# A change to a kernel

A Trainium2 kernel in raw Bass. Each change is traced through the code before it is run; then its result is given, and at the end why.

## The inputs

From the reference program:

~~~python
D_MODEL = 1024
BATCH = 1
SEQ = 512
DEPTH = 1
DEC_BATCH = 1
DEC_SEQ = 32
PAST_LEN = 1024
CHUNK = 64
Q_BLOCK = 128
ML_CHUNK = CHUNK
ML_HEADS = 4
ML_DK = 128
ML_DV = 128
SC_W = 512
CONV_W = 3
DA_HEADS = 4
DA_DQK = 64
DA_DV = 2 * DA_DQK
BR_W = 512
N_BRANCH = 3
D_FF = 2816
EPS = 1e-6
SPLIT_SIZES = (ML_HEADS * ML_DK, ML_HEADS * ML_DK, ML_HEADS * ML_DV, ML_HEADS * ML_DV, ML_HEADS, ML_HEADS,
               SC_W, SC_W, SC_W,
               DA_HEADS * 2 * DA_DQK, DA_HEADS * 2 * DA_DQK, DA_HEADS * DA_DV,
               N_BRANCH * D_MODEL)
IN_WIDTH = sum(SPLIT_SIZES)
kernel_name = "hybrid_mlstm_shortconv_diffattn_stream_step"
_drawn_inputs = setup_inputs
def setup_inputs(seed: int = 0) -> dict:
    key = jax.random.key(seed)
    ks = jax.random.split(key, 24)
    nrm = jax.random.normal
    f = jnp.float32
    return {
        "x_prompt": nrm(ks[0], (BATCH, SEQ, D_MODEL), f),
        "x_sample": nrm(ks[1], (DEC_BATCH, DEC_SEQ, D_MODEL), f),
        "cache_k": nrm(ks[2], (DEPTH, DEC_BATCH, PAST_LEN, DA_HEADS, 2 * DA_DQK), f),
        "cache_v": nrm(ks[3], (DEPTH, DEC_BATCH, PAST_LEN, DA_HEADS, DA_DV), f),
        "state_C": 0.1 * nrm(ks[4], (DEPTH, DEC_BATCH, ML_HEADS, ML_DK, ML_DV), f),
        "state_n": 0.1 * nrm(ks[5], (DEPTH, DEC_BATCH, ML_HEADS, ML_DK), f),
        "state_m": 0.5 * nrm(ks[6], (DEPTH, DEC_BATCH, ML_HEADS), f),
        "state_conv": nrm(ks[7], (DEPTH, DEC_BATCH, CONV_W - 1, SC_W), f),
        "state_ffn": nrm(ks[8], (DEPTH, DEC_BATCH, CONV_W - 1, 2 * D_FF), f),
        "norm1": 1.0 + 0.02 * nrm(ks[9], (DEPTH, D_MODEL), f),
        "w_in": nrm(ks[10], (DEPTH, D_MODEL, IN_WIDTH), f) * D_MODEL ** -0.5,
        "b_if": jnp.stack([0.1 * nrm(ks[11], (DEPTH, ML_HEADS), f),
                           3.0 + 0.1 * nrm(ks[12], (DEPTH, ML_HEADS), f)], axis=1),
        "ml_norm": 1.0 + 0.02 * nrm(ks[13], (DEPTH, ML_HEADS, ML_DV), f),
        "w_sc_conv": nrm(ks[14], (DEPTH, CONV_W, SC_W), f) * CONV_W ** -0.5,
        "da_lambda": 0.1 * nrm(ks[15], (DEPTH, 4, DA_DQK), f),
        "da_norm": 1.0 + 0.02 * nrm(ks[16], (DEPTH, DA_DV), f),
        "w_branch": nrm(ks[17], (DEPTH, N_BRANCH, BR_W, D_MODEL), f) * BR_W ** -0.5,
        "w_out": nrm(ks[18], (DEPTH, D_MODEL, D_MODEL), f) * D_MODEL ** -0.5,
        "norm2": 1.0 + 0.02 * nrm(ks[19], (DEPTH, D_MODEL), f),
        "w_up": nrm(ks[20], (DEPTH, D_MODEL, 2 * D_FF), f) * D_MODEL ** -0.5,
        "w_fconv": nrm(ks[21], (DEPTH, CONV_W, 2 * D_FF), f) * CONV_W ** -0.5,
        "w_down": nrm(ks[22], (DEPTH, D_FF, D_MODEL), f) * D_FF ** -0.5,
        "norm_f": 1.0 + 0.02 * nrm(ks[23], (D_MODEL,), f),
    }
def setup_inputs(seed=0):
    import zlib
    import numpy as np
    out = dict(_drawn_inputs(seed))
    spreads = {}
    factors = {'state_n': 3.988,
     'state_m': 3.271,
     'ml_norm': 8.0,
     'da_norm': 7.165,
     'norm2': 2.753,
     'norm_f': 2.909}
    for name, (base, spread) in spreads.items():
        noise = np.random.default_rng([zlib.crc32(name.encode()), seed]).standard_normal(out[name].shape)
        drawn = base * np.exp(spread * noise) if base else spread * noise
        out[name] = __import__('jax').numpy.asarray(drawn.astype(out[name].dtype))
    for name, factor in factors.items():
        out[name] = (out[name] * factor).astype(out[name].dtype)
    return out
~~~

## The kernel

This version passes the check below. Parts that the changes do not touch are left out, as marked.

~~~python
import concourse.bass as bass
from concourse import mybir
from contextlib import ExitStack
F32 = mybir.dt.float32
F32R = mybir.dt.float32r
ALU = mybir.AluOpType
ACT = mybir.ActivationFunctionType
AX = mybir.AxisListType
P = 128
DM = 1024
KD = DM // P
TP, TS, PAST = 512, 32, 1024
S0 = TP
T = S0 + TS
HALF = T // 2
CUT = HALF - TS
TW = T + 4
TILES = [(0, P), (P, P), (2 * P, P), (3 * P, P), (S0, TS)]
H = 4
BW = 512
DFF = 2816
JF = DFF // P
JU = 2 * JF
EPS = 1e-6
LAM_INIT = 0.2
NEG = -1e30
KQ = 4
UNIT = KQ * P
NRAW, NSPLIT = 4, 5
AHEAD = NSPLIT - 1
W_IN_AT = dict(mq=0, mk=512, mv=1024, mo=1536, sb=2056, sc=2568, sx=3080, dq=3592, dk=4104, dv=4616)
GATES_AT, BRANCH_AT = 2048, 5128
ML_ORDER = (4, 0, 1, 2, 3)
X_ORDER = (4, 0, 1, 2, 3)
A11, A12, A22, S1, S2, S3, S4 = range(7)
LEFT = {1: A11, 2: A12, 3: S4, 4: A22, 5: S1, 6: S2, 7: S3}
T_SLOT = {5: 0, 6: 1, 7: 2, 4: 3}
QUARTER = {1: (0, 0), 2: (1, 0), 3: (1, 1)}
A21 = S4
LEFT_AT = {S1: KD + 1, S2: KD + 2, S3: KD + 3, S4: KD + 4}
def streaming_encoder_step(nc, x_prompt, x_sample, cache_k, cache_v, state_C, state_n, state_m, state_conv,
# ... lines 42 to 45 left out
    ORDER, block_of = [], {}
    def add(kind, *a):
        block_of[(kind, *a)] = len(block_of)
        ORDER.append((kind, a, block_of[(kind, *a)]))
    def unit(kind, *a):
        ORDER.append((kind, a, None))
    def prod(pair, *ws):
        for w in ws:
            add("p", pair, w)
    def tok(pair, i):
        name, jj = pair
        if i < 2:
            add("tok", (name, 2 * jj + i))
        else:
            add("tokS", pair)
# ... lines 61 to 87 left out
    clock, due = [0], []
    def at_time(time, *step):
        due.append((time, len(due), step))
    def tick(amount):
        clock[0] += amount
        for x in sorted(due):
            if x[0] <= clock[0]:
                due.remove(x)
                unit(*x[2])
    at_time(1, "left", 3)
    at_time(2, "rows", 2)
    for u in range(5):
        t0 = 32 + 9 * u
        for dt, sub in ((0, "lw"), (1, "s"), (1, "w"), (2, "qi"), (2, "pt"), (2, "kw"), (4, "n"), (5, "rd"), (6, "sq"),
                        (6, "c"), (6, "rr"), (7, "hn"), (8.9, "h"), (10, "hm")):
            at_time(t0 + dt, "ml", sub, u)
        if ML_ORDER[u] >= 3:
            at_time(t0 + 10, "ml", "out", u)
# ... lines 106 to 116 left out
    def put(pair, w):
        prod(pair, w)
        if w == 3:
            c = clock[0] + 1
            for dt, name, sub in ((1, "mo", "tanh"), (2, "mo", "y"), (3, "mo", "hi"), (3, "mo", "lo"), (1, "gt", "tanh"),
                                  (1, "sx", "u0"), (2, "sx", "w0"), (3, "sx", "u1"), (4, "sx", "w1"),
                                  (4, "sx", "c0"), (6, "sx", "c1"), (1, "sb", "y"), (3, "sb", "hi"), (5, "sb", "lo")):
                if pair[0][:2] == name:
                    at_time(c + dt, "post", pair, sub)
        tick(1)
    def project(pair, i, banks, order):
        br, j = int(pair[0][2]), 2 * pair[1] + i
        assert br < 2 or not [x for x in due if x[2][0] == "at"]
        pr_banks[("pr", br, j)] = (banks, order)
        add("pr", br, j)
        if br == 2:
            at_time(clock[0] + 3, "mg", j)
        tick(2)
# ... lines 135 to 172 left out
    last = pairs[-1]
# ... lines 174 to 198 left out
    def n_of(pair, w):
        return block_of[("p", pair, w)]
    BY_DVE = {"small", "xT", "gtr", "pr", "wo", "up", "dn", "state"}
    drained, count = {}, {"act": 0, "dve": 0}
    merged_at = {q: max(n_of(q, 5), n_of(q, 7)) for q in pairs}
    for kind, a, n in ORDER:
# ... lines 205 to 221 left out
        if kind in ("tok", "tokS") and a[0][0] == "mk":
            early[0] += 1
            return (4 + early[0] % 4,)
        if kind in ("tok", "tokS", "gtr"):
# ... lines 226 to 235 left out
    for kind, a, n in ORDER:
# ... lines 237 to 267 left out
    for kind, a, n in ORDER:
# ... lines 269 to 285 left out
    def u_of(pair, w):
        return first_unit[n_of(pair, w)]
# ... lines 288 to 304 left out
    def tmp_user(key, sem_name, value, row=None, rows=1):
        if row is None:
            row = 2 * pair_turn[0]
            pair_turn[0] ^= 1
        tmp_row[key] = row
        tmp_before[key] = [holder[r] for r in range(row, row + rows) if holder[r]]
        for r in range(row, row + rows):
            holder[r] = (sem_name, value)
    n_y = n_x = 0
    y_no = {}
    for kind, a, n in ORDER:
        if kind in ("wo", "dn"):
# ... lines 317 to 342 left out
    with ctx:
        def sem(name):
            return ctx.enter_context(nc.semaphore(name))
        def up32(n):
            return (n + 31) // 32 * 32
        top = [up32(nc.sbuf_base)]
        def place(name, shape, at=None, dt=F32):
            size = 4
            for n in shape[1:]:
                size *= n
            here = top[0] if at is None else at
            if at is None:
                top[0] += up32(size)
                assert top[0] <= nc.sbuf_top, top[0] - nc.sbuf_top
            return nc.alloc_sbuf_tensor_at(name, shape, dt, offset=here)
        def span(floats):
            at = top[0]
            top[0] += up32(4 * floats)
            return at
        D = ctx.enter_context(nc.psum_tensor("D", [P, 4, 512], F32))
        X = ctx.enter_context(nc.psum_tensor("X", [P, 4, 512], F32))
# ... lines 364 to 366 left out
        T_AT = span(4 * UNIT)
        tw = place("tw", [P, 4, UNIT], T_AT)
        raw_if = place("raw_if", [P, KD, 2 * H])
        A_AT = span(14 * KQ * HALF)
        a_h = place("a_h", [P, 7, KQ, HALF], A_AT, F32R)
        a_l = place("a_l", [P, 7, KQ, HALF], A_AT + 28 * KQ * HALF, F32R)
        a_f = place("a_f", [P, 7, KQ, HALF], A_AT + 28 * KQ * HALF)
        ident_r = place("ident", [P, P], dt=F32R)
        mean_r = place("mean_w", [P, P], dt=F32R)
        causal = place("causal", [P, P], dt=F32R)
        ident, mean_w = ident_r[:].bitcast(F32), mean_r[:].bitcast(F32)
        sel = place("sel", [H, H])
        vec = place("vec", [P, 41])
        hist = place("hist", [P, 2, JU])
        fcw = place("fcw", [P, 3, JU])
        conv_last = place("conv_last", [P, 2, 2, 4])
        b_i, b_f, m_s = place("b_i", [H, 1]), place("b_f", [H, 1]), place("m_s", [H, 1])
        neg_lam = place("neg_lam", [P, 1])
        lam_e = place("lam_e", [P, 2])
        m_half = place("m_half", [P, 1])
# ... lines 387 to 396 left out
        TMP_AT = span(4 * TW)
        tmp = place("tmp", [P, 4, TW], TMP_AT)
        B_AT = top[0]
        def at(offset, name, shape, dt=F32):
            size = 4
            for n in shape[1:]:
                size *= n
            assert B_AT + offset + size <= nc.sbuf_top, (name, B_AT + offset + size - nc.sbuf_top)
            return place(name, shape, B_AT + offset, dt)
# ... lines 406 to 415 left out
        rows_t = at(71840, "rows", [H, 8, T])
        row = {nm: rows_t[:, i, :] for i, nm in enumerate(("lf", "ig", "cum", "m", "u", "g", "inter", "em"))}
        mkT = at(0, "mkT", [P, 4, T])
        mk_tok = at(8704, "mk_tok", [P, 5, H, P])
        mv_tok = at(18944, "mv_tok", [P, 5, H, P + 1])
        f_tmp = at(29280, "f_tmp", [P, 2, T])
        ui = at(33632, "ui", [H, 2, T])
        row["u"], row["inter"] = ui[:, 0, :], ui[:, 1, :]
        C_p = at(40032, "C_p", [P, H, P + 1])
        C_s = at(42112, "C_s", [P, H, P + 1])
        mqT = at(44192, "mqT", [P, 4, T])
        dkT = at(52896, "dkT", [P, 4, T])
        dv_tok = at(61600, "dv_tok", [P, 5, H, P])
        dqT = at(71840, "dqT", [P, 4, T])
# ... lines 430 to 454 left out
        H_AT = A_AT
        h_h = place("h_h", [P, KD, T], H_AT, F32R)
        h_l = place("h_l", [P, KD, T], H_AT + 4 * KD * T, F32R)
        X_AT = H_AT + 8 * KD * T
        xT = place("xT", [P, KD, T], X_AT)
        REST_AT = X_AT + 4 * KD * T
# ... lines 461 to 464 left out
        GG_AT = TMP_AT + 8 * TW
# ... lines 466 to 471 left out
        Y_AT = H_AT + 2 * up32(4 * T)
# ... lines 473 to 478 left out
        x_spill = nc.dram_tensor("x_spill", [P, KD, T], F32).ap()
        sems = {}
        for nm in (
# ... lines 482 to 485 left out
                "sq_x rs_x rs_sum sq_done sq_added norm_mm rs_ready diag_ready rstd_mm rstd_ready "
                "hh_act hl_dve "
                "rows_act rows_dve  "
                "ml_lw ml_scores ml_w ml_qi ml_pt ml_kw ml_num ml_c ml_rd ml_ssq ml_rr ml_hn ml_ht ml_hm "
                "ck_tr ck_dve ck_act "
                "at_s at_mx at_exp at_wd at_tr at_wt at_o at_sq at_rr at_on at_ot at_yc "
                "vec_ready lam_dve lam_act mask_ready "
                "tanh_done y_v y_h y_split yc_split "
                "x_used u_ready cu_ready conv_kept "
                "merged_added merged_v merged_h merged_split "
                "hist_ready acc_ready conv_done th_ready silu_done g_ready gh_ready gl_ready "
                "y_tr y_copied y_dve y_act "
                "cst_ready out_k out_v out_m out_C state_out y_out "
# ... lines 499 to 502 left out
        S = sems
        def wait_drained(eng, n):
            e, v = drained[n]
            eng.wait_ge(S[e + "_drained"], v)
        def wait_pair(eng, pair):
            wait_drained(eng, n_of(pair, 4))
            wait_drained(eng, n_of(pair, 3))
        def wait_tmp_free(eng, key):
            for name, v in tmp_before[key]:
                eng.wait_ge(S[name], v)
        def tmp_of(key):
            return tmp[:, tmp_row[key], 0:T]
        def tmp_pair(key):
            return tmp[:, tmp_row[key]:tmp_row[key] + 2, 0:T]
        def bank(i):
            return (D if i < 4 else X)[:, i % 4, :]
        def banks(n):
            if len(banks_of[n]) == 1:
                return bank(banks_of[n][0])
            lo = banks_of[n][0]
            return (D if lo < 4 else X)[:, lo % 4:lo % 4 + 2, :]
        def dbuf(n):
            return banks(n)[:, :, 0:HALF]
        def chain_bank(pair, w):
            i = pair_banks[pair][{2: 1, 5: 2, 3: 2}.get(w, 0)]
            return bank(i)[:, 0:HALF]
        def dst_of(pair, blk, half):
            name, jj = pair
            cols = slice(HALF * half, HALF * half + HALF)
            full = {"mq": mqT, "dk": dkT, "dq": dqT, "sc": scb}.get(name)
            if full is not None:
                return full[:, 2 * jj + blk, cols]
            if name in ("mv", "dv"):
                return f_tmp[:, blk, cols]
            return tmp[:, tmp_row[pair] + blk, cols]
        def scale_of(pair):
            return 64 ** -0.5 if pair[0] == "dq" else 1.0
        def two(ap):
            return ap.rearrange("p (a b) -> p a b", a=2)
        def gapped(row, dense):
            for cols, wide in ((slice(0, CUT), T), (slice(CUT, HALF), TW)):
                yield two(row[:, 0:wide])[:, :, cols], dense[:, :, cols]
        def src_tok(name, j):
            return {"mk": mkT[:, j, :], "mv": f_tmp[:, j % 2, :], "dk": dkT[:, j, :], "dv": f_tmp[:, j % 2, :]}[name]
        def slot_of(item):
            k = {"dn": (8, 8, 6)[item[2]] if item[0] == "dn" else 0}.get(item[0], KQ)
            width = P if item[0] == "dn" else 2 * P
            return raw[:, ITEMS.index(item) % NRAW, 0:k * width].rearrange("p (k f) -> p k f", k=k)
        def quarter(pair, k, blk):
            return slot_of((pair, k))[:, :, P * blk:P * blk + P]
        def t_view(pair, w):
            return tw[:, T_SLOT[w], :].rearrange("p (k f) -> p k f", k=KQ)
        def whole_view(g):
            what, k0, m, c0 = UNITS[g]
            if what in pair_no:
                return quarter(what, *QUARTER[k0]) if k0 in QUARTER else t_view(what, k0)
            return slot_of(what)[:, k0:k0 + m, c0:c0 + P]
        def split_view(w, g):
            m, f = UNITS[g][2], P if g else 36
            return w[:, g % NSPLIT, 0:m * f].rearrange("p (k f) -> p k f", k=m)
        def wait_item(eng, item):
            i = ITEMS.index(item)
            eng.wait_ge(raw_in[i % NRAW], 16 * (i // NRAW + 1))
        def wait_whole(eng, g):
            what, w = UNITS[g][0:2]
            if g == 0:
                eng.wait_ge(S["if_in"], 16)
            elif what not in pair_no:
                wait_item(eng, what)
            elif w in QUARTER:
                wait_item(eng, (what, QUARTER[w][0]))
            else:
                eng.wait_ge(S["t_ready"], t_no[(what, w)] + 1)
        def wait_split_slot(eng, g):
            if g >= NSPLIT:
                name, v = unit_used[g - NSPLIT]
                eng.wait_ge(S[name], v)
        def wait_item_read(eng, item):
            if item[0] in pair_no:
                q, k = item
                eng.wait_ge(S["wl_ready"], max(u_of(q, w) for w in ((1,), (2, 3))[k]) + 1)
                eng.wait_ge(S["t_ready"], max(t_no[(q, w)] for w in ((5, 6, 7), (4, 7))[k]) + 1)
            else:
                eng.wait_ge(S["wl_ready"], item_last[item] + 1)
        def left_of(x, k):
            return x[:, A11:A21 + 1:A21, k] if k < KQ else x[:, A12:A22 + 1, k - KQ]
        def units(n):
            return range(first_unit[n], first_unit.get(n + 1, len(UNITS)))
# ... lines 591 to 595 left out
            def small(dst, src):
                sp.dma_start(dst, src).then_inc(S["small_in"], 16)
# ... lines 598 to 640 left out
        def _(pool):
            g = nc.gpsimd
            chain = [0]
            def link(ins):
                chain[0] += 1
                ins.then_inc(S["pool_chain"], 1)
                pool.wait_ge(S["pool_chain"], chain[0])
            link(g.memset(ident, 0.0))
            g.affine_select(out=ident_r[:], in_=ident_r[:], compare_op=ALU.not_equal, fill=1.0, base=0,
                            pattern=[[-1, P]], channel_multiplier=1).then_inc(S["const_ready"], 1)
            g.memset(mean_w, 1.0 / DM).then_inc(S["const_ready"], 1)
            link(g.memset(causal[:].bitcast(F32), 0.0))
            g.affine_select(out=causal[:], in_=causal[:], compare_op=ALU.is_ge, fill=NEG, base=0,
                            pattern=[[1, P]], channel_multiplier=-1).then_inc(S["const_ready"], 1)
            g.memset(m_half[:], -0.5).then_inc(S["const_ready"], 1)
            g.memset(ssx[:], 1.0).then_inc(S["const_ready"], 1)
            g.memset(C_p[:], 0.0).then_inc(S["const_ready"], 1)
            link(g.memset(sel[:], 0.0))
            g.affine_select(out=sel[:], in_=sel[:], compare_op=ALU.not_equal, fill=1.0, base=0,
                            pattern=[[-1, H]], channel_multiplier=1).then_inc(S["const_ready"], 1)
            def rstd_small(x, scale, out, done):
                link(g.tensor_scalar(x, x, 1.0 / P, EPS, ALU.mult, ALU.add))
                link(g.tensor_tensor(x, x, m_half[0:x.shape[0], 0:1].to_broadcast(list(x.shape)), ALU.pow))
                g.tensor_tensor(out, x, scale, ALU.mult).then_inc(S[done], 1)
            def low_g(j):
                pool.wait_ge(S["gh_ready"], j + 1)
                g.tensor_tensor(g_l[:, j, :], acc[0][:, j % 2, 0:T], g_h[:, j, :].bitcast(F32), ALU.subtract)\
                    .then_inc(S["gl_ready"], 1)
# ... lines 669 to 671 left out
            for kind, a, n in ORDER:
                if kind == "xT":
                    c, L = a[0], TILES[a[0]][1]
                    pool.wait_ge(S["sq_x"], X_ORDER.index(c) + 1)
                    s = ssx[0:L, c:c + 1]
                    link(g.tensor_scalar(s, s, 1.0 / DM, EPS, ALU.mult, ALU.add))
                    g.tensor_tensor(s, s, m_half[0:L, 0:1], ALU.pow).then_inc(S["rs_x"], 1)
                elif kind in ("wo", "dn") and a[0] < KD - 1:
                    r = {"wo": 1, "dn": 2}[kind]
# ... lines 681 to 691 left out
                elif kind == "ml" and a[0] == "kw":
                    u, c = a[1], ML_ORDER[a[1]]
                    L = TILES[c][1]
                    pool.wait_ge(S["ml_w"], u + 1)
                    if u >= 1:
                        pool.wait_ge(S["ml_num"], u)
                    wait_drained(pool, block_of[("tokS", ("mk", 1))])
                    g.tensor_tensor(kw[0:L], mk_tok[0:L, c], w_ml[0:L, :, L - 1:L].to_broadcast([L, H, P]),
                                    ALU.mult).then_inc(S["ml_kw"], 1)
# ... lines 701 to 721 left out
                elif kind == "gtr":
                    pool.wait_ge(S["rows_dve"], 5)
                    pool.dma_start(p_m[0, 0].unsqueeze(1), row["m"][:, TP - 1:TP],
                                   allow_slow_non_contiguous=True).then_inc(S["out_m"], 16)
                    pool.dma_start(s_m[0, 0].unsqueeze(1), row["m"][:, T - 1:T],
                                   allow_slow_non_contiguous=True).then_inc(S["out_m"], 16)
                elif kind == "post" and a[1] in ("u0", "u1"):
                    j = 2 * a[0][1] + int(a[1][1])
# ... lines 730 to 732 left out
                elif kind == "mg":
                    j = a[0]
                    pool.wait_ge(S["out_v"], 64)
                    pool.wait_ge(S["merged_h"], j + 1)
                    g.tensor_tensor(mg_l[:, j, :], merged[:, j, :], mg_h[:, j, :].bitcast(F32), ALU.subtract).then_inc(S["merged_split"], 1)
                elif kind == "at" and a[0] == "rr":
                    u = a[1]
                    pool.wait_ge(S["at_sq"], u + 1)
                    rstd_small(assq[:, u % 2:u % 2 + 1], rsum[:, u % 4, 0:1], arr[:, u % 2:u % 2 + 1], "at_rr")
                elif kind == "sample" and a == ("ex", 0):
                    pool.wait_ge(S["out_C"], 64)
                    link(g.memset(late_half[:], 0.0))
                    link(g.memset(late_half[0:1, 0:64], NEG))
                    g.memset(late_half[64:65, 0:64], NEG).then_inc(S["mask_ready"], 1)
                    pool.wait_ge(S["mask_ready"], 1)
                elif kind == "at" and a[0] == "yc":
                    u = a[1]
# ... lines 750 to 756 left out
                        yh, yl = (y[:, h, P * i:P * i + P] for y in (yc_h, yc_l))
                    link(g.tensor_copy(yh, src))
                    g.tensor_tensor(yl, src, yh.bitcast(F32), ALU.subtract).then_inc(S["yc_split"], 1)
                elif kind == "left" and a[0] == 3:
                    pool.wait_ge(S["al_ready"], LEFT_AT[S4])
                    g.memset(mv_tok[:, :, :, P:P + 1], 1.0).then_inc(S["const_ready"], 1)
                elif kind == "norm" and a[0]:
                    pool.wait_ge(S["rs_sum"], a[0])
                    g.tensor_tensor(ssx[:], ssx[:], m_half[:].to_broadcast([P, 5]), ALU.pow)\
                        .then_inc(S["rs_ready"], 1)
                elif kind == "up":
                    j, part = a
                    jj = j + JF * part
# ... lines 770 to 790 left out
        def _(act):
            sc = nc.scalar
            chain = [0]
            def link(ins):
                chain[0] += 1
                ins.then_inc(S["act_chain"], 1)
                act.wait_ge(S["act_chain"], chain[0])
            act.dma_start(x_s[0:TS, :], x_sample[0]).then_inc(S["xs_in"], 16)
            act.wait_ge(S["const_ready"], 7)
            sc.activation(kap[:], m_half[:], ACT.Square)
            for i, c in enumerate(X_ORDER):
                L = TILES[c][1]
                act.wait_ge(x_in[c] if c < 4 else S["xs_in"], 16)
                if i >= 1:
                    act.wait_ge(S["sq_x"], i)
                sc.activation(tmp[0:L].rearrange("p a b -> p (a b)")[:, 0:DM],
                              x_t[:, c, :] if c < 4 else x_s[0:TS, :], ACT.Square, accum_out=ssx[0:L, c:c + 1]).then_inc(S["sq_x"], 1)
            def late(dst, src):
                act.dma_start(dst, src, allow_slow_non_contiguous=True).then_inc(S["late_in"], 16)
            late(b_i[:], b_if[0, 0].unsqueeze(1))
            late(b_f[:], b_if[0, 1].unsqueeze(1))
# ... lines 812 to 815 left out
            def split(g):
                wait_whole(act, g)
                wait_split_slot(act, g)
                if g == 0:
                    act.wait_ge(S["gates_zeroed"], 1)
                    for at_col, col in ((0, 0), (32, H)):
                        last = sc.activation(split_view(w_h, 0)[:, :, at_col:at_col + H], raw_if[:, :, col:col + H],
                                             ACT.Copy)
                    last.then_inc(S["wh_ready"], 1)
                else:
                    sc.activation(split_view(w_h, g), whole_view(g), ACT.Copy).then_inc(S["wh_ready"], 1)
            def high_left(q):
                act.wait_ge(S["s_ready"], LEFT_AT[q] - KD)
                sc.activation(a_h[:, q], f_x[:, 0:KQ, 0:HALF] if q == S4 else a_f[:, q], ACT.Copy)\
                    .then_inc(S["ah_ready"], 1)
            def high_g(j):
                act.wait_ge(S["g_ready"], j + 1)
                sc.activation(g_h[:, j, :], acc[0][:, j % 2, 0:T], ACT.Copy).then_inc(S["gh_ready"], 1)
            def square_block(r, j, n):
                wait_drained(act, n)
                wait_tmp_free(act, ("sq", r, j))
                sc.activation(tmp_of(("sq", r, j)), xT[:, j, :], ACT.Square).then_inc(S["sq_done"], 1)
            for kind, a, n in ORDER:
# ... lines 839 to 959 left out
                elif kind == "rows" and a[0] == 0:
                    wait_drained(act, block_of[("if",)])
                    link(sc.activation(row["g"], row["lf"], ACT.Abs))
                    link(sc.activation(row["g"], row["g"], ACT.Exp, scale=-1.0))
                    sc.activation(row["g"], row["g"], ACT.Ln, bias=1.0).then_inc(S["rows_act"], 1)
                elif kind == "rows" and a[0] == 2:
                    act.wait_ge(S["rows_dve"], 6)
                    sc.activation(row["em"], row["m"], ACT.Exp, scale=-1.0)
                    sc.activation(row["inter"][:, 0:P], row["u"][:, 0:P], ACT.Exp)
                    for col, L in TILES[1:4]:
                        sc.activation(row["inter"][:, col:col + L], row["u"][:, col:col + L], ACT.Exp,
                                      bias=row["m"][:, col - 1:col])
                    sc.activation(row["inter"][:, S0:T], row["u"][:, S0:T], ACT.Exp, bias=m_s[:])\
                        .then_inc(S["rows_act"], 2)
                elif kind == "ml" and a[0] in ("w", "sq", "hm"):
                    sub, u = a
                    c = ML_ORDER[u]
                    col, L = TILES[c]
                    if sub == "w":
                        act.wait_ge(S["ml_lw"], u + 1)
                        wait_drained(act, block_of[("gtr", 0)])
                        if u >= 1:
                            act.wait_ge(S["ml_pt"], u)
# ... lines 983 to 1005 left out
                elif kind == "ck":
                    act.wait_ge(S["ck_tr"], a[0] + 1)
                    sc.activation(ckT[:, 2 * a[0] + 1, :].rearrange("p (a b) -> p a b", a=2), X[:, 2:4, :],
                                  ACT.Copy).then_inc(S["ck_act"], 1)
                    if a[0] == 1:
                        act.dma_start(cv[:], cache_v[0, 0].rearrange("(b p) h d -> p b (h d)", p=P))\
# ... lines 1012 to 1077 left out
        def _(dve):
            v = nc.vector
            chain = [0]
            def link(ins):
                chain[0] += 1
                ins.then_inc(S["dve_chain"], 1)
                dve.wait_ge(S["dve_chain"], chain[0])
# ... lines 1085 to 1119 left out
            def low_left(q):
                dve.wait_ge(S["ah_ready"], LEFT_AT[q])
                v.tensor_tensor(a_l[:, q], f_x[:, 0:KQ, 0:HALF] if q == S4 else a_f[:, q], a_h[:, q].bitcast(F32),
                                ALU.subtract).then_inc(S["al_ready"], 1)
            def sum_left(out, x, y, op):
                v.tensor_tensor(out, x, y, op).then_inc(S["s_ready"], 1)
            def combine(u, p0, p1):
                s = psum_p[:, u % 2, :]
                dve.wait_ge(S["at_exp"], u + 2)
                if u == 0:
                    dve.wait_ge(S["lam_dve"], 3)
                link(v.reciprocal(rsum[:, u % 4, :], s))
                link(v.scalar_tensor_tensor(out=kap[:], in0=s[:, 0:1], scalar=rsum[:, u % 4, 1:2], in1=neg_lam[:],
                                            op0=ALU.mult, op1=ALU.mult))
                v.scalar_tensor_tensor(out=p0, in0=p1, scalar=kap[:], in1=p0, op0=ALU.mult, op1=ALU.add)\
                    .then_inc(S["at_wd"], 1)
            for kind, a, n in ORDER:
                B = banks(n) if n is not None and kind != "p" else None
# ... lines 1138 to 1145 left out
                    v.tensor_copy(vec[:], B[:, 0, 0:41]).then_inc(S["vec_ready"], 1)
# ... lines 1147 to 1160 left out
                    v.tensor_tensor(neg_lam[:], neg_lam[:], lam_e[:, 0:1], ALU.subtract).then_inc(S["lam_dve"], 1)
# ... lines 1162 to 1176 left out
                    def low(j):
                        dve.wait_ge(S["ah_ready"], j + 1)
                        v.tensor_tensor(left_of(a_l, j), two(f_x[:, j, :]), left_of(a_h, j).bitcast(F32), ALU.subtract)\
                            .then_inc(S["al_ready"], 1)
# ... lines 1181 to 1210 left out
                elif kind in ("norm", "mean"):
                    r = 2 if kind == "mean" else a[0]
                    M = X[:, 0:2] if r == 1 else dbuf(block_of[("dn", KD - 2)])
# ... lines 1214 to 1250 left out
                elif kind == "rows" and a[0] == 0:
                    wait_drained(dve, block_of[("xT", X_ORDER[-1])])
                    link(v.memset(row["em"], 1.0))
                    for col, _ in TILES:
                        last = v.memset(row["em"][:, col:col + 1], 0.0)
                    last.then_inc(S["rows_dve"], 1)
                elif kind == "rows" and a[0] == 1:
                    dve.wait_ge(S["rows_act"], 1)
                    wait_drained(dve, block_of[("if",)])
                    dve.wait_ge(S["rows_dve"], 1)
                    v.scalar_tensor_tensor(out=row["lf"], in0=row["lf"], scalar=0.0, in1=row["g"], op0=ALU.min,
                                           op1=ALU.subtract).then_inc(S["rows_dve"], 1)
                    dve.wait_ge(S["rows_dve"], 2)
                    v.tensor_tensor_scan(row["cum"], row["em"], row["lf"], 0.0, ALU.mult, ALU.add)
                    v.tensor_tensor_scan(row["m"][:, 0:TP], row["lf"][:, 0:TP], row["ig"][:, 0:TP], 0.0,
                                         ALU.add, ALU.max).then_inc(S["rows_dve"], 2)
                    v.tensor_tensor_scan(row["m"][:, S0:T], row["lf"][:, S0:T], row["ig"][:, S0:T], m_s[:],
                                         ALU.add, ALU.max).then_inc(S["rows_dve"], 1)
                    dve.wait_ge(S["rows_dve"], 5)
                    v.tensor_tensor(row["g"], row["ig"], row["cum"], ALU.subtract)
                    v.tensor_tensor(row["u"], row["cum"], row["m"], ALU.subtract).then_inc(S["rows_dve"], 1)
                elif kind == "gtr":
                    dve.wait_ge(S["dense_done"], n + 1)
                    for t, s in ((gT, 0), (emT, 1)):
                        v.tensor_copy(t[:, 0:4, :], B[:, 32 * s:32 * s + 16].rearrange("p (c h) -> p c h", c=4))
                        last = v.tensor_copy(t[0:TS, 4, :], B[0:TS, 32 * s + 16:32 * s + 20])
                    last.then_inc(S["dve_drained"], 1)
                elif kind == "ml" and a[0] in ("qi", "pt", "rd", "c", "hn"):
# ... lines 1279 to 1281 left out
                    C = C_p if c < 4 else C_s
                    num = X[0:L, 0:2, 0:2 * (P + 1)].rearrange("p a (b e) -> p a b e", b=2)
                    if sub == "qi":
# ... lines 1285 to 1288 left out
                        v.tensor_tensor(qi[:, :, 0:L], mqT[:, :, col:col + L], inter[:, :, 0:L], ALU.mult)
                        v.tensor_copy(il[:], inter[:, :, L - 1]).then_inc(S["ml_qi"], 1)
                    elif sub == "pt":
                        dve.wait_ge(S["ml_w"], u + 1)
# ... lines 1293 to 1453 left out
        def _(pe):
# ... lines 1455 to 1488 left out
                def k_tile(n, g, k, kx):
                    wh, wl = split_view(w_h, g), split_view(w_l, g)
                    for i, (w, x) in enumerate(((wh, a_h), (wh, a_l), (wl, a_h))):
                        for half in range(2):
                            last = t.matmul(banks(n)[0:w.shape[2], half, 0:HALF], w[:, k, :], left_of(x, kx)[:, half, :],
                                            start=kx == 0 and i == 0, stop=kx == KD - 1 and i == 2)
                    return last
# ... lines 1496 to 1509 left out
            def strassen_product(n, q, w):
                g, left = first_unit[n], LEFT[w]
                pe.wait_ge(S["wl_ready"], g + 1)
                if q == pairs[0] and left in LEFT_AT:
                    pe.wait_ge(S["al_ready"], LEFT_AT[left])
                wh, wl, out = split_view(w_h, g), split_view(w_l, g), chain_bank(q, w)
                for k in range(KQ):
                    for i, (wt, x) in enumerate(((wh, a_h), (wh, a_l), (wl, a_h))):
                        last = t.matmul(out, wt[:, k, :], x[:, left, k, :], start=w in (1, 2, 5) and k == i == 0,
                                        stop=k == KQ - 1 and i == 2, skip_group_check=True)
                last.then_inc(S["dense_done"], 1)
            def wait_h():
                def wait(k):
                    if KD - 3 <= k < KD - 1:
                        mean_square(1, k - (KD - 3), X[:, k - (KD - 3), 0:5])
                    pe.wait_ge(S["hl_dve"], k + 1)
                return wait
            def mean_square(r, part, out):
                pe.wait_ge(S[("sq_added", "sq_done")[part]], (KD - 1 + part) * r)
                src = tmp_of(("sq", r, KD - 1)) if part else ssum[r][:]
                for c, (col, L) in enumerate(TILES):
                    last = t.matmul(out[0:L, c:c + 1], src[:, col:col + L], mean_w[:, 0:1], start=True, stop=True)
                last.then_inc(S["norm_mm"], 1)
            def spread_rstd(out, before, tiles):
                for i, c in enumerate(tiles):
                    L = TILES[c][1]
                    pe.wait_ge(S["diag_ready"], before + i + 1)
                    last = t.matmul(out[:, c // 4, P * (c % 4):P * (c % 4) + L], mean_w[0:L, :],
                                    diag[0:L, c, 0:L], start=True, stop=True)
                return last
            def turn_over(times, out=X[:, 3, 2 * P:3 * P]):
                for _ in range(times):
                    t.matmul(out, ident, mean_w, start=True, stop=True)
            pe.wait_ge(S["const_ready"], 2)
            turn_over(6)
            for kind, a, n in ORDER:
                if n is not None:
                    for m in waits_of[n]:
                        wait_drained(pe, m)
                B = banks(n) if n is not None and kind != "p" else None
# ... lines 1550 to 1553 left out
                    t.transpose(B[:, 1, 0:66], small_c[0:66, 0, :], ident[0:66, 0:66])
                    t.transpose(B[:, 1, 66:132], small_c[0:66, 1, :], ident[0:66, 0:66])\
                        .then_inc(S["dense_done"], 1)
                elif kind == "xT":
                    c, L = a[0], TILES[a[0]][1]
                    if c == X_ORDER[0]:
                        pe.wait_ge(S["const_ready"], 7)
                    pe.wait_ge(x_in[c] if c < 4 else S["xs_in"], 16)
                    src = x_t[:, c, :] if c < 4 else x_s[0:TS, :]
                    for j in range(KD):
                        last = t.transpose(B[:, j // 4, P * (j % 4):P * (j % 4) + L], src[:, P * j:P * j + P],
                                           ident[0:L, 0:L])
                    last.then_inc(S["dense_done"], 1)
                    turn_over((0, 0, 2, 3, 0)[X_ORDER.index(c)])
                elif kind == "rstd":
                    turn_over(4)
                    spread_rstd(B, 0, X_ORDER).then_inc(S["dense_done"], 1)
                    for m in waits_of[block_of[("if",)]]:
                        wait_drained(pe, m)
                    turn_over(10, banks(block_of[("if",)])[:, 0, 0:P])
                elif kind == "norm":
                    if a[0] == 2:
                        mean_square(2, 1, banks(block_of[("dn", KD - 2)])[:, 1, 0:5])
                elif kind == "mean":
                    wait_drained(pe, block_of[("dn", KD - 2)])
                    mean_square(2, 0, banks(block_of[("dn", KD - 2)])[:, 0, 0:5])
                elif kind == "mk" and a[0] == 0:
# ... lines 1581 to 1601 left out
                elif kind in ("tok", "tokS"):
                    name, j = a[0]
                    if kind == "tok":
                        if name == "mk":
                            wait_drained(pe, block_of[("mk", j)])
                        else:
                            wait_pair(pe, (name, j // 2))
# ... lines 1609 to 1614 left out
                elif kind == "gtr":
                    pe.wait_ge(S["rows_act"], 2)
                    for s, nm in enumerate(("g", "em")):
                        for c, (col, L) in enumerate(TILES):
                            last = t.transpose(B[0:L, 32 * s + H * c:32 * s + H * c + H], row[nm][:, col:col + L], ident[0:H, 0:H])
                    last.then_inc(S["dense_done"], 1)
                elif kind == "ml" and a[0] in ("lw", "s", "n", "h"):
# ... lines 1622 to 1624 left out
                    C = C_p if c < 4 else C_s
                    hs = range(H)
                    if sub == "lw":
                        if u == 0:
                            wait_pair(pe, ("mq", 1))
                            pe.wait_ge(S["rows_act"], 3)
                            for i in range(4, 8):
                                wait_drained(pe, last_user[i])
                        else:
                            pe.wait_ge(S["ml_c"], u)
                        lw = X[:, 0, :].rearrange("p (h t) -> p h t", h=H)[:, :, 0:L]
                        t.matmul(lw[0:L], ident_r[0:L, 0:L], causal[0:L, 0:L].unsqueeze(1).to_broadcast([L, H, L]),
                                 start=True, stop=False, skip_group_check=True)
                        for h in hs:
                            last = t.matmul(X[0:L, 0, P * h:P * h + L], sel[:, h:h + 1].to_broadcast([H, L]), row["u"][:, col:col + L],
                                     start=False, stop=True, skip_group_check=True)
                        last.then_inc(S["ml_lw"], 1)
                    elif sub == "s":
                        for h in hs:
                            t.matmul(X[:, 2, P * h:P * h + L], sel[:, h:h + 1].to_broadcast([H, P]), row["inter"][:, col:col + L],
                                     start=True, stop=True)
                        for h in hs:
                            last = t.matmul(X[0:L, 1, P * h:P * h + L], mkT[:, h, col:col + L],
                                            mqT[:, h, col:col + L], start=True, stop=True)
                        last.then_inc(S["ml_scores"], 1)
                    elif sub == "n":
                        if u >= 1:
                            pe.wait_ge(S["ml_hm"], u)
                        pe.wait_ge(S["ml_pt"], u + 1)
                        pe.wait_ge(S["ml_qi"], u + 1)
                        pe.wait_ge(S["ml_kw"], u + 1)
                        if u == 0:
                            wait_drained(pe, block_of[("tokS", ("mv", 1))])
                            pe.wait_ge(S["const_ready"], 8)
                        for h in hs:
                            o = X[0:L, h // 2, 129 * (h % 2):129 * (h % 2) + 129]
                            t.matmul(o, qi[:, h, 0:L], C[:, h, :], start=True, stop=False)
                            t.matmul(o, p_ml[0:L, h, 0:L], mv_tok[0:L, c, h, :], start=False, stop=True)
                        for h in hs:
                            last = t.matmul(X[:, 2 + h // 2, 129 * (h % 2):129 * (h % 2) + 129], kw[0:L, h, :],
# ... lines 1665 to 1771 left out
_INS = ["x_prompt", "x_sample", "cache_k", "cache_v", "state_C", "state_n", "state_m", "state_conv", "state_ffn",
        "norm1", "w_in", "b_if", "ml_norm", "w_sc_conv", "da_lambda", "da_norm", "w_branch", "w_out", "norm2",
        "w_up", "w_fconv", "w_down", "norm_f"]
_OUTS = [(1, TP, DM), (1, TS, DM),
# ... lines 1776 to 1779 left out
def kernel(**inputs):
# ... lines 1781 to 1785 left out
    for name in _INS:
        a = _np.ascontiguousarray(inputs[name])
        arrays[f"in_{name}"] = a
        args.append(nc.dram_tensor(f"in_{name}", a.shape, mybir.dt.from_np(a.dtype), kind="ExternalInput").ap())
    for i, shape in enumerate(_OUTS):
        args.append(nc.dram_tensor(f"out_{i}", shape, F32, kind="ExternalOutput").ap())
# ... lines 1792 to 1795 left out
~~~

## The check

Each version is built for the chip and then run in the instruction-level simulator with its race detector on. The run must end, and the outputs must be finite and agree with the reference within bounds. A version can fail by a data race, a semaphore race, a deadlock, NaN or inf, wrong values, a read of memory that it has not written, or a refusal by the build. The simulator fills memory that was never written with NaN and refuses most reads of bytes that still belong to an earlier tile.

## Change 1, to the kernel above

~~~diff
--- before.py
+++ after.py
@@ -96,6 +96,7 @@
                 unit(*x[2])
     at_time(1, "left", 3)
     at_time(2, "rows", 2)
+    at_time(5, "rows", 3)
     for u in range(5):
         t0 = 32 + 9 * u
         for dt, sub in ((0, "lw"), (1, "s"), (1, "w"), (2, "qi"), (2, "pt"), (2, "kw"), (4, "n"), (5, "rd"), (6, "sq"),
@@ -375,7 +376,7 @@
         mean_r = place("mean_w", [P, P], dt=F32R)
         causal = place("causal", [P, P], dt=F32R)
         ident, mean_w = ident_r[:].bitcast(F32), mean_r[:].bitcast(F32)
-        sel = place("sel", [H, H])
+        sel = place("sel", [P, H], dt=F32R)
         vec = place("vec", [P, 41])
         hist = place("hist", [P, 2, JU])
         fcw = place("fcw", [P, 3, JU])
@@ -420,7 +421,10 @@
         mv_tok = at(18944, "mv_tok", [P, 5, H, P + 1])
         f_tmp = at(29280, "f_tmp", [P, 2, T])
         ui = at(33632, "ui", [H, 2, T])
-        row["u"], row["inter"] = ui[:, 0, :], ui[:, 1, :]
+        ui_r = at(33632, "ui_r", [P, 2, T], F32R)
+        rows_r = at(71840, "rows_r", [H, 8, T], F32R)
+        ui_high = rows_r[:, 4:7:2, :]
+        row["u"], row["inter"] = ui[0:H, 0, :], ui[0:H, 1, :]
         C_p = at(40032, "C_p", [P, H, P + 1])
         C_s = at(42112, "C_s", [P, H, P + 1])
         mqT = at(44192, "mqT", [P, 4, T])
@@ -489,7 +493,7 @@
                 "ml_lw ml_scores ml_w ml_qi ml_pt ml_kw ml_num ml_c ml_rd ml_ssq ml_rr ml_hn ml_ht ml_hm "
                 "ck_tr ck_dve ck_act "
                 "at_s at_mx at_exp at_wd at_tr at_wt at_o at_sq at_rr at_on at_ot at_yc "
-                "vec_ready lam_dve lam_act mask_ready "
+                "vec_ready sel_ready ui_zeroed ui_split lam_dve lam_act mask_ready "
                 "tanh_done y_v y_h y_split yc_split "
                 "x_used u_ready cu_ready conv_kept "
                 "merged_added merged_v merged_h merged_split "
@@ -652,12 +656,14 @@
             link(g.memset(causal[:].bitcast(F32), 0.0))
             g.affine_select(out=causal[:], in_=causal[:], compare_op=ALU.is_ge, fill=NEG, base=0,
                             pattern=[[1, P]], channel_multiplier=-1).then_inc(S["const_ready"], 1)
-            g.memset(m_half[:], -0.5).then_inc(S["const_ready"], 1)
             g.memset(ssx[:], 1.0).then_inc(S["const_ready"], 1)
             g.memset(C_p[:], 0.0).then_inc(S["const_ready"], 1)
-            link(g.memset(sel[:], 0.0))
-            g.affine_select(out=sel[:], in_=sel[:], compare_op=ALU.not_equal, fill=1.0, base=0,
-                            pattern=[[-1, H]], channel_multiplier=1).then_inc(S["const_ready"], 1)
+            link(g.memset(sel[:].bitcast(F32), 0.0))
+            for first in (64, 96):
+                g.affine_select(out=sel[first:first + 32, :], in_=sel[first:first + 32, :], compare_op=ALU.not_equal,
+                                fill=1.0, base=0, pattern=[[-1, H]], channel_multiplier=1)                    .then_inc(S["sel_ready"], 1)
+                pool.wait_ge(S["sel_ready"], (first - 32) // 32)
+            g.memset(m_half[:], -0.5).then_inc(S["const_ready"], 1)
             def rstd_small(x, scale, out, done):
                 link(g.tensor_scalar(x, x, 1.0 / P, EPS, ALU.mult, ALU.add))
                 link(g.tensor_tensor(x, x, m_half[0:x.shape[0], 0:1].to_broadcast(list(x.shape)), ALU.pow))
@@ -760,6 +766,9 @@
                 elif kind == "left" and a[0] == 3:
                     pool.wait_ge(S["al_ready"], LEFT_AT[S4])
                     g.memset(mv_tok[:, :, :, P:P + 1], 1.0).then_inc(S["const_ready"], 1)
+                    pool.wait_ge(S["const_ready"], 7)
+                    g.memset(ui_r[64:P].bitcast(F32), 0.0).then_inc(S["ui_zeroed"], 1)
+                    pool.wait_ge(S["ui_zeroed"], 1)
                 elif kind == "norm" and a[0]:
                     pool.wait_ge(S["rs_sum"], a[0])
                     g.tensor_tensor(ssx[:], ssx[:], m_half[:].to_broadcast([P, 5]), ALU.pow)\
@@ -796,7 +805,7 @@
                 ins.then_inc(S["act_chain"], 1)
                 act.wait_ge(S["act_chain"], chain[0])
             act.dma_start(x_s[0:TS, :], x_sample[0]).then_inc(S["xs_in"], 16)
-            act.wait_ge(S["const_ready"], 7)
+            act.wait_ge(S["const_ready"], 6)
             sc.activation(kap[:], m_half[:], ACT.Square)
             for i, c in enumerate(X_ORDER):
                 L = TILES[c][1]
@@ -971,6 +980,10 @@
                                       bias=row["m"][:, col - 1:col])
                     sc.activation(row["inter"][:, S0:T], row["u"][:, S0:T], ACT.Exp, bias=m_s[:])\
                         .then_inc(S["rows_act"], 2)
+                    act.wait_ge(S["rows_act"], 3)
+                    act.wait_ge(S["ui_zeroed"], 1)
+                    sc.activation(ui_high, ui[0:H], ACT.Copy).then_inc(S["ui_split"], 1)
+                    sc.activation(ui_r[64:64 + H], ui[0:H], ACT.Copy).then_inc(S["ui_split"], 1)
                 elif kind == "ml" and a[0] in ("w", "sq", "hm"):
                     sub, u = a
                     c = ML_ORDER[u]
@@ -1269,6 +1282,10 @@
                     dve.wait_ge(S["rows_dve"], 5)
                     v.tensor_tensor(row["g"], row["ig"], row["cum"], ALU.subtract)
                     v.tensor_tensor(row["u"], row["cum"], row["m"], ALU.subtract).then_inc(S["rows_dve"], 1)
+                elif kind == "rows" and a[0] == 3:
+                    dve.wait_ge(S["ui_split"], 1)
+                    dve.wait_ge(S["ui_zeroed"], 1)
+                    v.tensor_tensor(ui_r[96:96 + H], ui[0:H], ui_high.bitcast(F32), ALU.subtract).then_inc(S["ui_split"], 1)
                 elif kind == "gtr":
                     dve.wait_ge(S["dense_done"], n + 1)
                     for t, s in ((gT, 0), (emT, 1)):
@@ -1537,10 +1554,11 @@
                     last = t.matmul(out[:, c // 4, P * (c % 4):P * (c % 4) + L], mean_w[0:L, :],
                                     diag[0:L, c, 0:L], start=True, stop=True)
                 return last
-            def turn_over(times, out=X[:, 3, 2 * P:3 * P]):
+            def turn_over(times, out=X[:, 3, :]):
                 for _ in range(times):
-                    t.matmul(out, ident, mean_w, start=True, stop=True)
-            pe.wait_ge(S["const_ready"], 2)
+                    t.matmul(out.rearrange("p (a b) -> p a b", a=4), ident_r[:],
+                             ident_r[:].unsqueeze(1).to_broadcast([P, 4, P]), start=True, stop=True)
+            pe.wait_ge(S["const_ready"], 1)
             turn_over(6)
             for kind, a, n in ORDER:
                 if n is not None:
@@ -1557,20 +1575,20 @@
                 elif kind == "xT":
                     c, L = a[0], TILES[a[0]][1]
                     if c == X_ORDER[0]:
-                        pe.wait_ge(S["const_ready"], 7)
+                        pe.wait_ge(S["const_ready"], 6)
                     pe.wait_ge(x_in[c] if c < 4 else S["xs_in"], 16)
                     src = x_t[:, c, :] if c < 4 else x_s[0:TS, :]
                     for j in range(KD):
                         last = t.transpose(B[:, j // 4, P * (j % 4):P * (j % 4) + L], src[:, P * j:P * j + P],
                                            ident[0:L, 0:L])
                     last.then_inc(S["dense_done"], 1)
-                    turn_over((0, 0, 2, 3, 0)[X_ORDER.index(c)])
+                    turn_over((0, 0, 0, 1, 0)[X_ORDER.index(c)])
                 elif kind == "rstd":
-                    turn_over(4)
+                    turn_over(3)
                     spread_rstd(B, 0, X_ORDER).then_inc(S["dense_done"], 1)
                     for m in waits_of[block_of[("if",)]]:
                         wait_drained(pe, m)
-                    turn_over(10, banks(block_of[("if",)])[:, 0, 0:P])
+                    turn_over(9, banks(block_of[("if",)])[:, 0, :])
                 elif kind == "norm":
                     if a[0] == 2:
                         mean_square(2, 1, banks(block_of[("dn", KD - 2)])[:, 1, 0:5])
@@ -1628,6 +1646,8 @@
                         if u == 0:
                             wait_pair(pe, ("mq", 1))
                             pe.wait_ge(S["rows_act"], 3)
+                            pe.wait_ge(S["ui_split"], 3)
+                            pe.wait_ge(S["sel_ready"], 2)
                             for i in range(4, 8):
                                 wait_drained(pe, last_user[i])
                         else:
@@ -1636,12 +1656,12 @@
                         t.matmul(lw[0:L], ident_r[0:L, 0:L], causal[0:L, 0:L].unsqueeze(1).to_broadcast([L, H, L]),
                                  start=True, stop=False, skip_group_check=True)
                         for h in hs:
-                            last = t.matmul(X[0:L, 0, P * h:P * h + L], sel[:, h:h + 1].to_broadcast([H, L]), row["u"][:, col:col + L],
+                            last = t.matmul(X[0:L, 0, P * h:P * h + L], sel[64:100, h:h + 1].to_broadcast([36, L]), ui_r[64:100, 0, col:col + L],
                                      start=False, stop=True, skip_group_check=True)
                         last.then_inc(S["ml_lw"], 1)
                     elif sub == "s":
                         for h in hs:
-                            t.matmul(X[:, 2, P * h:P * h + L], sel[:, h:h + 1].to_broadcast([H, P]), row["inter"][:, col:col + L],
+                            t.matmul(X[:, 2, P * h:P * h + L], sel[64:100, h:h + 1].to_broadcast([36, P]), ui_r[64:100, 1, col:col + L],
                                      start=True, stop=True)
                         for h in hs:
                             last = t.matmul(X[0:L, 1, P * h:P * h + L], mkT[:, h, col:col + L],
@@ -1655,7 +1675,7 @@
                         pe.wait_ge(S["ml_kw"], u + 1)
                         if u == 0:
                             wait_drained(pe, block_of[("tokS", ("mv", 1))])
-                            pe.wait_ge(S["const_ready"], 8)
+                            pe.wait_ge(S["const_ready"], 7)
                         for h in hs:
                             o = X[0:L, h // 2, 129 * (h % 2):129 * (h % 2) + 129]
                             t.matmul(o, qi[:, h, 0:L], C[:, h, :], start=True, stop=False)
~~~

### Trace

1. The diff, hunk by hunk.
- `at_time(5, "rows", 3)`: one more unit without a block number.
- `sel`: `[H, H]` F32 becomes `[P, H]` F32R.
- `ui_r` at 33632, `[P, 2, T]` F32R. `rows_r` over `rows_t`. `ui_high` is rows 4 and 6 of it.
- New semaphores `sel_ready`, `ui_zeroed`, `ui_split`.
- Pool prologue: `m_half` moves last, and `sel` is zeroed and given diagonals at 64 and 96 on its own semaphore.
- Pool `left 3`: wait for `const_ready` 7, then zero `ui_r[64:P]`.
- ACT: the first wait goes from 7 to 6, and two copies follow `rows 2`.
- DVE: `rows 3` subtracts into `ui_r[96:100]`.
- PE: `turn_over` runs on F32R over all 512 columns, with new counts and `const_ready` waits. `lw` and `s` contract 36 partitions from 64.

2. `const_ready` counts. The order is now ident 1, mean_w 2, causal 3, ssx 4, C_p 5, m_half 6, and ones in `mv_tok` 7. ACT waits for 6 and then reads `m_half` and accumulates into `ssx`; both are covered. PE `xT` waits for 6, which covers ident and mean_w. PE `n` waits for 7, which covers the ones and C_p. The first `turn_over` reads only `ident_r`, and value 1 belongs to ident. Pool's own `pow` on `m_half` follows `sq_x`, which ACT raises after value 6. Every printed wait matches.

3. Is `sel` complete when read? The linked memset zeroes all 128 rows. The loop runs for 64 and 96. Its waits are `(64-32)//32 = 1` and `(96-32)//32 = 2`, each met by the select just issued. Each select starts on a quadrant boundary and covers 32 rows, giving a diagonal at 64..67 and one at 96..99 if the channel index counts from the operand's first partition. Rows 68..95 and the other entries stay zero. PE waits for `sel_ready` 2. The memset through an F32 view followed by an F32R select has the same form as `causal`, which already feeds an F32R matmul. `sel` occupies 16 bytes per partition before and after, so placement does not move.

4. Does the zeroing of `ui_r` hit live bytes? `[2, 544]` floats take 4352 bytes, 33632..37984. `f_tmp` ends at 29280 + 4352 = 33632, and `C_p` starts at 40032. Rows 0..3, holding u and inter, lie outside partitions 64..127. Earlier tiles there are not all printed. Pool first waits for `al_ready` 12, the last left-half split, so the input tiles and `f_x` have been consumed by then. Later tiles over these bytes must already be ordered behind the `lw` and `s` reads of rows 0..3, and the new reads sit in the same PE instructions.

5. Does `ui_high` overlap a live row? Names are lf 0, ig 1, cum 2, m 3, u 4, g 5, inter 6, em 7. Slots 4 and 6 belong to u and inter, which are redirected to `ui`. Slice 4:7:2 gives exactly those two, shape `[4, 2, 544]`. `dqT` covers 71840..80544, slots 0..3, so it stops before slot 4. Tiles from 80544 up are in left-out lines. Slots 5 and 7 beside it stay live until `gtr`, so an overlapping tile covering those slots must come after that. The DVE read is at time 5.

6. Order of writers. ACT `rows 2` waits for `rows_dve` 6, writes inter, raises `rows_act` to 1 + 2 = 3 and waits for 3. It then waits for `ui_zeroed` 1 and issues both copies. The first reads complete u and inter. The second writes partitions 64..67 after the memset. DVE waits for `ui_split` 1. Can another increment meet it? DVE's own comes later and ACT's two retire in order, so value 1 always means that `ui_high` exists. DVE writes 96..99, disjoint from ACT's second copy. PE waits for 3, the sum of all increments. Both DVE inputs start at partition 0, so the quadrant hazard of the Trainium skill's page on VectorE does not arise.

7. Is there a cycle? Pool reaches `left 3` at time 1, ACT `rows 2` at time 2 and DVE `rows 3` at time 5. `ui_zeroed` depends on `al_ready` 12, from left splits earlier in ORDER on ACT and DVE. No edge points back from those to `rows 2`. The extra `due` entry shifts tie-break lengths by one. Ties fall to tuples whose leading strings compare, and all engines follow the same ORDER. No cycle appears.

8. The PE operands. `sel[64:100, h:h+1]` broadcast to `[36, L]` and `ui_r[64:100, 0, ...]` both start at partition 64, with K = 36 inside 64..127. All 36 rows are written: 64..67 high, 96..99 low, the rest zero, so no NaN enters. High plus low reconstructs u, and weights of 1.0 are exact in reduced precision. Values stay within the earlier accuracy class. For u = 0, c = 4 and L = 32, the group opens with K = 32 at row 0 and continues at row 64 in the same bank. The Trainium skill's PSUM page warns of concurrent writes from different row tiles of one tiling mode. Here K = 32 and K = 36 need different tile heights, so the measured case does not match exactly. This stays a small residual risk.

9. `turn_over`'s wider output. The output `X[:, 3, :]` viewed as `[P, 4, 128]` matches the moving shape `[P, 4, P]`: 512 fp32, one bank. Does it overwrite data formerly outside columns 256..384? `banks_for` is left out. `xT` fills columns around 256 in both banks, so `xT` data could not have been live in bank 7 before. `small` uses columns up to 132 and `rstd` up to 32 of its second bank, which could have escaped. Yet any unordered DVE read of bank 7 beside the old `turn_over` was already a bank conflict. In `rstd`, `turn_over` comes after the block's waits and before its own writes. The `if` bank is filled only after its `wait_drained` lines, before the real product. What is printed shows no fresh clobber, although placement of `small` cannot be checked.

10. Weighing. The riskiest new access is PE's read of `ui_r[64:100]`, closed by `pe.wait_ge(S["ui_split"], 3)` with the zeroing ahead of both writers. Remaining doubts are left-out `const_ready` waits, bank placement of `small`, and the mixed row tiles. None yields a failure on the printed lines, so a pass is expected.

Verdict before the run: it passes the check (chance of passing: 73 in 100).

### Result

The version passed the check.

## Why change 1 passed

A near version read memory that it had not written, or went out of bounds:

~~~text
RuntimeError: Attempt to read data for sbuf tensor ui_r_102 (id: 59) accessed memory that's potentially conflicting with
  - ui_101 (line 358, 
~~~

From that version to this one:

~~~diff
--- before.py
+++ after.py
@@ -421,5 +421,5 @@
         mv_tok = at(18944, "mv_tok", [P, 5, H, P + 1])
         f_tmp = at(29280, "f_tmp", [P, 2, T])
-        ui = at(33632, "ui", [P, 2, T])
+        ui = at(33632, "ui", [H, 2, T])
         ui_r = at(33632, "ui_r", [P, 2, T], F32R)
         rows_r = at(71840, "rows_r", [H, 8, T], F32R)
@@ -768,5 +768,5 @@
                     g.memset(mv_tok[:, :, :, P:P + 1], 1.0).then_inc(S["const_ready"], 1)
                     pool.wait_ge(S["const_ready"], 7)
-                    g.memset(ui[64:P], 0.0).then_inc(S["ui_zeroed"], 1)
+                    g.memset(ui_r[64:P].bitcast(F32), 0.0).then_inc(S["ui_zeroed"], 1)
                     pool.wait_ge(S["ui_zeroed"], 1)
                 elif kind == "norm" and a[0]:
~~~

The riskiest access is the PE read of `ui_r[64:100, ...]`. ACT writes partitions 64..67 and DVE 96..99, both under `ui_r`. Nothing but the Pool memset fills 68..95, so 28 of the 36 contracted rows depend on it. This version writes them with `g.memset(ui_r[64:P].bitcast(F32), 0.0)`, the same tensor that PE reads, and declares `ui` as `[H, 2, T]`, which ends at partition 3.

The near version declared `ui` as `[P, 2, T]` and zeroed through `ui[64:P]`. Its message says that a read for `ui_r` met memory potentially conflicting with `ui`. The reading instruction is not named; likely it is the PE matmul over 64:100. The rule comes from the message and the task's check: most reads are refused while their bytes belong to another tensor, even at the same address. The differing lines would leave the same zeros in the same bytes, so nothing printed makes the near version wrong on a chip (not run).

Order holds separately: `pool.wait_ge(S["const_ready"], 7)` precedes the memset, ACT and DVE both wait for `ui_zeroed`, and PE waits for `ui_split` 3, the total of two ACT increments and one DVE increment. `ui_high` is likewise written and read as `rows_r`.

The trace in hindsight. The forecast was right. Steps 6 and 8 decided it: the order of the three writers, and every one of the 36 rows filled. The gap is in steps 8 and 10, which say the rows are written and zeroed but never under which name, and that is what separates the near version. Step 4 on earlier tiles, step 5 on tiles from byte 80544 and on when slots 5 and 7 die, and step 9 on where `small` lies rest on left-out lines. The pass settles these for the checker. The row-tile doubt in step 8, K = 32 at row 0 followed by K = 36 at row 64 in one bank, stays open for the chip (not run).

To carry over. When a change lays a second typed tensor over the bytes of another, check for every partition of a read, zero padding included, that the last write went through the tensor being read.
